# A change to a kernel

A Trainium2 kernel in raw Bass. Each change is traced through the code before it is run; then its result is given, and at the end why.

## The inputs

From the reference program:

~~~python
D_MODEL = 1024
BATCH = 1
SEQ = 1024
DEPTH = 2
GRID_W = 64
CTX_LEN = 256
HEAD_DIM = 64
ROPE_THETA = 10000.0
EPS = 1e-6
ATTN_SCALE = HEAD_DIM ** -0.5
Q_BLOCK = 128
ATT_WIDTH = D_MODEL // 2
ATT_HEADS = ATT_WIDTH // HEAD_DIM
ATT_KV_HEADS = ATT_HEADS // 4
ATT_GROUP = ATT_HEADS // ATT_KV_HEADS
ATT_KV_WIDTH = ATT_KV_HEADS * HEAD_DIM
POOL_WINDOWS = (2, 4, 8, 16)
POOL_WIDTH = D_MODEL // 4
POOL_GROUP_DIM = POOL_WIDTH // len(POOL_WINDOWS)
NA_WIDTH = D_MODEL // 4
NA_HEADS = NA_WIDTH // HEAD_DIM
NA_KH_MAX = 8
NA_KW = 16
MIX_WIDTH = ATT_WIDTH + POOL_WIDTH + NA_WIDTH
IN_SPLITS = (ATT_WIDTH, ATT_KV_WIDTH, ATT_KV_WIDTH, ATT_WIDTH,
             POOL_WIDTH, POOL_WIDTH,
             NA_WIDTH, NA_WIDTH, NA_WIDTH, NA_WIDTH)
IN_OFFSETS = tuple(int(o) for o in np.cumsum((0,) + IN_SPLITS))
IN_WIDTH = IN_OFFSETS[-1]
SPLIT_POINTS = IN_OFFSETS[1:-1]
DEPTH_2 = 1
CHUNK = 64
PLE_DIM = 256
FOX_HEADS = 8
FOX_HEAD_DIM = 64
RWKV_HEADS = 8
DECAY_LORA = 64
def setup_inputs(seed=0):
    out = dict(first_inputs(seed))
    for name, value in second_inputs(seed + 1).items():
        if name != "x":
            out[name + "_2"] = value
    return out
def setup_inputs(seed=0):
    import zlib
    import numpy as np
    out = dict(_drawn_inputs(seed))
    spreads = {}
    factors = {'att_q_gain': 8.0,
     'att_k_gain': 8.0,
     'pool_scale': 3.705,
     'na_q_gain': 8.0,
     'na_k_gain': 8.0,
     'na_rpb': 8.0,
     'k_k_2': 3.84,
     'gn_g_2': 4.255,
     'gn_b_2': 22.029,
     'g_ple_2': 200.0,
     'g_ffn_2': 3.304,
     'conv_b_2': 3.218,
     'p_2': 8.0,
     'w_ple_gate_2': 8.0,
     'w_ple_up_2': 8.0}
    for name, (base, spread) in spreads.items():
        noise = np.random.default_rng([zlib.crc32(name.encode()), seed]).standard_normal(out[name].shape)
        drawn = base * np.exp(spread * noise) if base else spread * noise
        out[name] = __import__('jax').numpy.asarray(drawn.astype(out[name].dtype))
    for name, factor in factors.items():
        out[name] = (out[name] * factor).astype(out[name].dtype)
    return out
~~~

## The kernel

This version passes the check below. Parts that the changes do not touch are left out, as marked.

~~~python
from contextlib import ExitStack
import concourse.bass as bass
import numpy as np
from concourse import mybir
ACT = mybir.ActivationFunctionType
ALU = mybir.AluOpType
AX_X = mybir.AxisListType.X
F32 = mybir.dt.float32
F32R = mybir.dt.float32r
P = 128
D = 1024
KD = D // P
SEQ = 1024
# ... lines 14 to 19 left out
BANK = 512
# ... lines 21 to 49 left out
    half = 16
# ... lines 51 to 67 left out
    i, tt = np.arange(P)[:, None] % CHUNK, np.arange(CHUNK)[None]
# ... lines 69 to 77 left out
    for part in (0, C_LOW):
        minus_row[part:part + heads] = np.kron(-np.eye(heads), np.ones((1, P)))
    pick = np.zeros((P, NORM_TILES, 2 * NORM_TILES), np.float32)
    spread = np.zeros((2 * NORM_TILES, NORM_TILES, P), np.float32)
# ... lines 82 to 95 left out
    def __init__(self, eng, sem):
        self.eng, self.sem, self.n = eng, sem, 0
# ... lines 98 to 101 left out
class Program:
    def __init__(self, nc, ins, out, stack):
        self.nc, self.ins, self.out, self.stack = nc, ins, out, stack
        self.acc = stack.enter_context(nc.psum_tensor("acc", [P, 2, 3 * BANK], F32))
        self.aux = stack.enter_context(nc.psum_tensor("aux", [P, 2, BANK], F32))
        self.names = 0
        self.semaphores = []
    def sbuf(self, st, name, shape, dtype=F32, side="left"):
        self.names += 1
        return st.enter_context(self.nc.sbuf_tensor(f"{name}_{self.names}", shape, dtype, side=side))
# ... lines 112 to 115 left out
    def pair(self, st, name, shape, side="left"):
        return (self.sbuf(st, name + "_hi", shape, F32R, side), self.sbuf(st, name + "_lo", shape, F32R, side))
    def sem(self, name):
        self.names += 1
        self.semaphores.append(self.nc.alloc_semaphore(f"{name}_{self.names}"))
        return self.semaphores[-1]
# ... lines 122 to 125 left out
def keep_busy(pg, bank, times):
    for _ in range(times):
        pg.nc.tensor.matmul(bank[:, 0:P], pg.dense[:], pg.dense[:], start=True, stop=True)
# ... lines 129 to 138 left out
def full(ap):
    return ap.bitcast(F32)
class Weights:
    def __init__(self, pg, st, nk, ahead=None):
# ... lines 143 to 150 left out
        self.rounded, self.parted = pg.sem("weights_rounded"), pg.sem("weights_parted")
        self.first_rounded = pg.sem("first_weights_rounded")
        self.half = nk // 2
        self.half_loaded, self.half_parted = pg.sem("half_loaded"), pg.sem("half_parted")
class Ahead:
    def __init__(self, pg, st, nk, tiles):
        self.pg, self.tiles = pg, tiles
        self.raw = pg.sbuf(st, "weights", [P, 2, nk, P])
        self.hi, self.lo = pg.pair(st, "weights", [P, 2, nk, P])
    def begin(self):
        self.loaded = [self.pg.sem("ahead_loaded") for _ in range(2)]
        self.rounded, self.parted = self.pg.sem("ahead_rounded"), self.pg.sem("ahead_parted")
    def fetch(self, queue):
        for b in range(2):
            queue.dma_start(self.raw[:, b], self.tiles(b)).then_inc(self.loaded[b], 16)
    def high(self, act, b):
        act.wait_ge(self.loaded[b], 16)
        self.pg.nc.scalar.copy(self.hi[:, b], self.raw[:, b]).then_inc(self.rounded, 1)
# ... lines 169 to 176 left out
        first = tile_of(0, 0)
# ... lines 178 to 195 left out
    for j, (b, ks, loaded, parted) in enumerate(pieces):
# ... lines 197 to 203 left out
    for b, halves in ((0, (w.half_loaded, w.loaded[0])), (1, (w.loaded[1],))):
        for half in halves:
# ... lines 206 to 226 left out
def multiply(pg, pe, w, rhs, acc, chunks, nk, acc_ready, acc_free, n, turns=1, maker=None, beside=None):
# ... lines 228 to 230 left out
        hi, lo = rhs[b] if turns == 2 else rhs
# ... lines 232 to 256 left out
        for c0, cn in chunks:
# ... lines 258 to 287 left out
def flat(ap):
    return ap.rearrange("p a n -> p (a n)")
def gemm_store(pg, w_of, n, rhs, z, chunks, nk=KD, func=None, loads=()):
# ... lines 291 to 320 left out
def gemm_residual(pg, cn, w_of, n, rhs, x, parts, nk, store=None, squares=None, maker_in=None, beside_in=None, x_source=None, ahead=None):
# ... lines 322 to 326 left out
        maker = maker_in(st) if maker_in else None
# ... lines 328 to 430 left out
    def __init__(self, pg, cn, x, h, gain, u, rstd_all):
        self.pg, self.cn, self.x, self.h, self.gain, self.u, self.rstd_all = pg, cn, x, h, gain, u, rstd_all
        self.spread = pg.sem("x_spread")
        self.kept, self.scaled, self.rounded = pg.sem("x_rstd"), pg.sem("x_scaled"), pg.sem("x_rounded")
        self.even_parted, self.odd_parted = pg.sem("even_parted"), pg.sem("odd_parted")
# ... lines 436 to 439 left out
    def ready(self, pe, k):
        if k % 2:
            pe.wait_ge(self.odd_parted, k // 2 + 1)
        else:
            pe.wait_ge(self.even_parted, k // 2 + 1)
    def tensor(self, pe):
        nc, pg = self.pg.nc, self.pg
# ... lines 447 to 452 left out
        nc, pg = self.pg.nc, self.pg
        hi, lo = self.h
# ... lines 455 to 460 left out
    def gpsimd(self, pool):
        hi, lo = self.h
        for k in range(1, KD, 2):
            pool.wait_ge(self.rounded, k + 1)
            self.pg.nc.gpsimd.tensor_tensor(lo[:, k, :], self.u[1], full(hi[:, k, :]), ALU.subtract).then_inc(self.odd_parted, 1)
    def vector(self, dve):
        nc = self.pg.nc
        hi, lo = self.h
# ... lines 469 to 479 left out
def part_tiles(pg, tiles, dst, loads=()):
    nc = pg.nc
    hi, lo = dst
    rounded, parted = pg.sem("rounded"), pg.sem("parted")
# ... lines 484 to 503 left out
    nc, I = pg.nc, pg.ins
# ... lines 505 to 510 left out
        spread = pg.sbuf(st, "spread", [2 * NORM_TILES, NORM_TILES, P])
# ... lines 512 to 596 left out
    def __init__(self, q, maxima, blocks, v, k=None, keys=None, bias=None):
        self.q, self.k, self.keys, self.maxima, self.blocks, self.v, self.bias = q, k, keys, maxima, blocks, v, bias
def pair_attention(pg, cn, pairs, q_cols, totals, ring, first_idle, beside=None, mask=None, parts=None):
# ... lines 600 to 613 left out
    for b, (first, last, p, q0, qn) in enumerate(blocks):
# ... lines 615 to 621 left out
    for b, (first, last, p, q0, qn) in enumerate(blocks):
# ... lines 623 to 632 left out
        first, last, p, q0, qn = blocks[b]
# ... lines 634 to 659 left out
        whole = exps[blocks[blk][0] + 1][6] == 0
# ... lines 661 to 684 left out
        scored, exp_done, added = pg.sem("scored"), pg.sem("exp_done"), pg.sem("added")
        pool_added, dve_added = pg.sem("pool_added"), pg.sem("dve_added")
        out_copied, summed, inverted = pg.sem("out_copied"), pg.sem("summed"), pg.sem("inverted")
        spread, divided = pg.sem("spread"), pg.sem("divided")
        first_copied, part_rounded, parted = pg.sem("first_copied"), pg.sem("part_rounded"), pg.sem("parted")
        part_after, part_last = {}, []
        for b, (first, last, p, q0, qn) in enumerate(blocks if parts else ()):
# ... lines 692 to 696 left out
        halves = (slice(0, HD), slice(HD, P))
# ... lines 698 to 955 left out
    nc, I = pg.nc, pg.ins
# ... lines 957 to 971 left out
        cleared, masks_loaded = pg.sem("diagonals_cleared"), pg.sem("masks_loaded")
        placed = [pg.sem("diagonals_loaded") for _ in range(NA_HEADS)]
        flipped, masked, filled, own = pg.sem("flipped"), pg.sem("masked"), pg.sem("filled"), pg.sem("fill_made")
        turned, copied, rounded, rest_cleared = pg.sem("turned"), pg.sem("turn_copied"), pg.sem("keys_rounded"), pg.sem("rest_cleared")
# ... lines 976 to 1076 left out
    groups, by_dve, by_act, before = [], [], [], [0]
    for i, (p, qb, pieces, bias, tiles) in enumerate(units):
        for first in (0, 4):
# ... lines 1080 to 1089 left out
        ctx_max, neg_max, sums, inv_sums = (pg.sbuf(st, k, [P, 2, 2]) for k in ("ctx_max", "neg_max", "sums", "inv_sums"))
        banks = [pg.aux[:, 0, :]] + [pg.acc[:, b, 2 * BANK:] for b in range(2)]
# ... lines 1092 to 1174 left out
                def copy(t):
                    i, hh, first, m = groups[t]
                    dve.wait_ge(turned, t + 1)
                    if i >= 2:
                        dve.wait_ge(out_ready, i - 1)
                    nc.vector.tensor_copy(probs_t[:, i % 2, hh, first:first + m], banks[t % 3][:, 0:m * P].rearrange("p (a n) -> p a n", n=P)).then_inc(dve_copied, 1)
# ... lines 1181 to 1205 left out
                def copy(t):
                    i, hh, first, m = groups[t]
                    act.wait_ge(turned, t + 1)
                    if i >= 2:
                        act.wait_ge(out_ready, i - 1)
                    nc.scalar.copy(probs_t[:, i % 2, hh, first:first + m], banks[t % 3][:, 0:m * P].rearrange("p (a n) -> p a n", n=P)).then_inc(act_copied, 1)
# ... lines 1212 to 1244 left out
    def __init__(self, pg, cn, rows, l, mod, given, groups, slots, banks):
        self.pg, self.cn, self.rows, self.l, self.mod, self.groups, self.slots, self.banks = pg, cn, rows, l, mod, groups, slots, banks
        self.act_c, bias, gain, self.gains = given
        self.bias, self.gain = bias[:, l], gain[:, l]
        self.loaded = [pg.sem("weights_loaded") for _ in slots]
        self.acc_ready, self.copied, self.turned, self.added = pg.sem("mod_ready"), pg.sem("row_copied"), pg.sem("rows_turned"), pg.sem("mod_added")
        self.own = pg.sem("gains_made")
    def fetch(self, queue, i):
        n = len(self.slots)
        if i >= n:
            queue.wait_ge(self.acc_ready, i - n + 1)
        first = 4 * self.groups[i]
        tiles = self.pg.ins["w_mod"][self.l, first:first + 4].rearrange("t p k n -> p t k n")
        queue.dma_start(self.slots[i % n], tiles).then_inc(self.loaded[i % n], 16)
# ... lines 1259 to 1276 left out
        first = 4 * self.groups[i]
# ... lines 1278 to 1282 left out
        step = Counter(dve, self.own)
# ... lines 1284 to 1287 left out
    nc, I = pg.nc, pg.ins
    act_c, bias, gain, gains = given
    total, squares, _, rstd_all = scratch
    raw, w_hi, w_lo = weights
# ... lines 1292 to 1295 left out
    spread, kept = pg.sem("x_spread"), pg.sem("x_rstd")
# ... lines 1297 to 1299 left out
        slots = pg.sbuf(st, "weights", [P, 4, 4, KD, P])
# ... lines 1301 to 1381 left out
class Pooling:
    def __init__(self, pg, st, l, z, out, parts):
        self.pg, self.l, self.z, self.out = pg, l, z, out
        self.parts, first = [], POOL_PAD
# ... lines 1386 to 1394 left out
        self.loaded, self.own, self.cleared, self.pooled = pg.sem("pool_loaded"), pg.sem("pool_step"), pg.sem("weights_cleared"), pg.sem("pooled")
        self.plan = [("clear", 0, 0), ("clear", 1, 0)]
        for tile in range(2):
            self.plan += [("copy", tile, part) for part in range(len(parts))]
# ... lines 1399 to 1402 left out
        I, l = self.pg.ins, self.l
# ... lines 1404 to 1411 left out
        self.step = Counter(pool, self.own)
    def advance(self, pool, first, last):
        g, z, step = self.pg.nc.gpsimd, self.z, self.step
        for kind, tile, i in self.plan[first:last]:
# ... lines 1416 to 1431 left out
            else:
# ... lines 1433 to 1437 left out
                else:
                    done = g.tensor_tensor(z[:, tile, s0:s0 + n], mid, z[:, tile, s0:s0 + n], ALU.subtract)
# ... lines 1440 to 1452 left out
    nc, I = pg.nc, pg.ins
# ... lines 1454 to 1462 left out
    for j, (t, dst, cs) in enumerate(tiles):
# ... lines 1464 to 1468 left out
        gain = (0 if j < 4 else 1) if j < 6 else (2 if j < 8 else 3)
# ... lines 1470 to 1501 left out
        raw, w_hi, w_lo = weights
        gains = pg.sbuf(st, "gains", [P, 4])
        ones = pg.ones[:].to_broadcast([P, KD * P]).rearrange("p (k n) -> p k n", n=P)
        hi, lo = h
        stage, sq, cos, sin, rstd, turned, level, free = spare
        u, rstd_all = free[2:]
        loaded = [pg.sem("weights_loaded") for _ in range(2)]
        rounded, parted, small = pg.sem("weights_rounded"), pg.sem("weights_parted"), pg.sem("operands_loaded")
        acc_ready, kept, gains_ready = pg.sem("acc_ready"), pg.sem("chunk_kept"), pg.sem("gains_ready")
# ... lines 1511 to 1525 left out
                def fetch(j):
                    sp.dma_start(raw[:, j % 2], I["w_in"][l, tiles[j][0]]).then_inc(loaded[j % 2], 16)
# ... lines 1528 to 1696 left out
    def __init__(self, pg, tiles, dst, gate, gates_dram, loads):
        self.pg, self.tiles, self.h, self.gates_dram, self.loads = pg, tiles, dst, gates_dram, loads
        self.n, self.gate, self.ring = len(tiles), gate, gate.shape[1]
        self.gate_loaded = [pg.sem("gate_loaded") for _ in range(self.ring)]
        self.loaded, self.gated, self.rounded = pg.sem("operands_loaded"), pg.sem("gated"), pg.sem("rounded")
        self.even_parted, self.odd_parted = pg.sem("even_parted"), pg.sem("odd_parted")
# ... lines 1703 to 1716 left out
    def ready(self, pe, k):
        if k % 2:
            pe.wait_ge(self.odd_parted, k // 2 + 1)
        else:
            pe.wait_ge(self.even_parted, k // 2 + 1)
# ... lines 1722 to 1728 left out
    def gpsimd(self, pool):
        hi, lo = self.h
        for k in range(1, self.n, 2):
            cols = slice(0, self.tiles[k].shape[-1])
            pool.wait_ge(self.rounded, k + 1)
            self.pg.nc.gpsimd.tensor_tensor(lo[:, k, cols], self.tiles[k], full(hi[:, k, cols]), ALU.subtract).then_inc(self.odd_parted, 1)
# ... lines 1735 to 1743 left out
def first_block(pg, cn, x_dram, arena):
    nc, I = pg.nc, pg.ins
    gates_dram = nc.dram_tensor("mixer_gates", (P, KD, TOK), F32, kind="Internal").ap()
# ... lines 1747 to 2018 left out
def branches(pg, cn, x, names, cols, conv, ops, tail, end_decay, minus_c, drams):
# ... lines 2020 to 2081 left out
    with ExitStack() as st:
# ... lines 2083 to 2112 left out
        scaled, own = pg.sem("scaled"), pg.sem("dve_step")
# ... lines 2114 to 2128 left out
        with nc.Block() as block:
            @block.sync
            def _(sp):
                def fetch(j):
                    sp.dma_start(raw_w[:, j % 2], I[kinds[j][1]][kinds[j][2]]).then_inc(loaded[j % 2], 16)
# ... lines 2134 to 2280 left out
            def _(act):
                step = Counter(act, act_step)
# ... lines 2283 to 2375 left out
            def _(dve):
                step = Counter(dve, own)
                tt, stt = nc.vector.tensor_tensor, nc.vector.scalar_tensor_tensor
# ... lines 2379 to 2461 left out
def rwkv_scan(pg, cn, z, a_in, b_in, end_decay, tail):
# ... lines 2463 to 2499 left out
    with ExitStack() as st:
# ... lines 2501 to 2517 left out
        loaded, made = pg.sem("masks_loaded"), pg.sem("inner_made")
# ... lines 2519 to 2523 left out
        halves = (slice(0, CHUNK), slice(CHUNK, P))
# ... lines 2525 to 2530 left out
        with nc.Block() as block:
# ... lines 2532 to 2671 left out
            def _(dve):
                step = Counter(dve, own)
                tt = nc.vector.tensor_tensor
# ... lines 2675 to 2776 left out
def rwkv_finish(pg, cn, z, cols, y, bonus_dram, parts, loads, minus_row, causal, c_parts):
# ... lines 2778 to 2780 left out
    with ExitStack() as st:
# ... lines 2782 to 2790 left out
        var_ready, std_ready, inverted, spread = pg.sem("var_ready"), pg.sem("std_ready"), pg.sem("inverted"), pg.sem("spread")
        scaled, with_bonus, done = pg.sem("scaled"), pg.sem("with_bonus"), pg.sem("tile_done")
# ... lines 2793 to 2795 left out
        with nc.Block() as block:
# ... lines 2797 to 2872 left out
            def _(dve):
                tt, stt = nc.vector.tensor_tensor, nc.vector.scalar_tensor_tensor
# ... lines 2875 to 2887 left out
                for p in range(R_TILES):
# ... lines 2889 to 2895 left out
                    tt(bonus[:, p, :], bonus[:, p, :], flat(pg.aux[:]), ALU.mult).then_inc(done, 1)
# ... lines 2897 to 2901 left out
LEFT = ("A11", "S2", "A12", "S1", "S3", "S4", "A22")
RIGHT = ("B11", "T2", "B21", "T1", "T3", "B22", "T4")
# ... lines 2904 to 2911 stand in the diff
    def fetch(self, queue, i, tiles):
        n = len(self.raws)
        for dst, tile in zip(self.raws[i % n], tiles):
            queue.dma_start(dst, tile).then_inc(self.loaded[i % n], 16)
    def block(self, i, o):
        first, second = self.raws[i % len(self.raws)]
        name = LEFT[o]
        if name[0] == "S":
            return self.sums[:, int(name[1]) - 1]
# ... lines 2921 to 2924 left out
    def add(self, pool, i):
        tt = self.pg.nc.gpsimd.tensor_tensor
        first, second = self.raws[i % len(self.raws)]
# ... lines 2928 to 2930 left out
        if i:
            pool.wait_ge(self.parted, SEVEN * i)
        tt(s1, a21, a22, ALU.add).then_inc(self.summed, 1)
        pool.wait_ge(self.summed, 4 * i + 1)
        tt(s2, s1, a11, ALU.subtract).then_inc(self.summed, 1)
        tt(s3, a11, a21, ALU.subtract).then_inc(self.summed, 1)
        pool.wait_ge(self.summed, 4 * i + 2)
        tt(s4, a12, s2, ALU.subtract).then_inc(self.summed, 1)
# ... lines 2939 to 2944 stand in the diff
            self.wait_loaded(act, i)
        self.pg.nc.scalar.copy(self.hi[:, o], self.block(i, o)).then_inc(self.rounded, 1)
    def low(self, pool, i, o):
# ... lines 2948 to 2962 stand in the diff
            for t in range(BANK // P):
# ... lines 2964 to 3019 stand in the diff
        self.first, self.level, self.other = held
        self.first_kept, self.bank_free = pg.sem("first_kept"), pg.sem("bank_free")
    def wait_bank(self, pe, i, o):
        if o == 0:
            pe.wait_ge(self.first_kept, i)
        else:
            pe.wait_ge(self.bank_free, (SEVEN - 1) * (i - 1) + o)
    def keep_first(self, act, i):
        act.wait_ge(self.made, SEVEN * i + 1)
        if i:
            act.wait_ge(self.bank_free, (SEVEN - 1) * (i - 1) + 2)
        self.pg.nc.scalar.copy(self.first, self.banks[0]).then_inc(self.first_kept, 1)
    def step(self, dve, i, o, dst):
        tt = self.pg.nc.vector.tensor_tensor
# ... lines 3034 to 3048 left out
        elif o == 5:
            op = tt(dst[1], self.other, bank, ALU.add)
        else:
            dve.wait_ge(self.bank_free, (SEVEN - 1) * i + 4)
            op = tt(dst[2], self.level, bank, ALU.add)
        op.then_inc(self.bank_free, 1)
def feed_forward(pg, cn, x, x_dram, g_dram, conv, conv_b, gain):
    nc, I = pg.nc, pg.ins
    w_up, w_down = I["w_up_2"], I["w_down_2"]
# ... lines 3058 to 3064 stand in the diff
        whole, operand_lo = pg.alike(st, "operand_lo", shape)
        operands = (operand_hi, operand_lo)
        shape = [P, SEVEN, HALF, P]
        plain, w_hi = pg.alike(st, "weights_hi", shape)
        w_parts = (w_hi, pg.sbuf(st, "weights_lo", shape, F32R))
# ... lines 3070 to 3091 stand in the diff
        g_rounded, g_parted = pg.sem("g_rounded"), pg.sem("g_parted")
        d_loaded, d_rounded, d_parted = [pg.sem("down_loaded") for _ in range(2)], pg.sem("down_rounded"), pg.sem("down_parted")
# ... lines 3094 to 3097 left out
        up_tiles = lambda i: [w_up[t] for t in (i, i + FF_TILES)]
        def wait_slot(eng, t):
            if t < n_slots:
                eng.wait_ge(w.made, SEVEN * final + t // 2 + 1)
            else:
                eng.wait_ge(d_made, KD * (1 if t - n_slots < parts[0][1] else 2))
# ... lines 3104 to 3112 stand in the diff
                def down_weights(q):
                    p0, n, t = jobs[q]
                    if q >= 2:
# ... lines 3116 to 3155 stand in the diff
                def three(out, o, j, start, stop):
                    nc.tensor.matmul(out, w.hi[:, o, j, :], operands[0][:, o, j, :], start=start, stop=False)
# ... lines 3158 to 3176 stand in the diff
                for q, (p0, n, t) in enumerate(jobs):
                    b = q % 2
# ... lines 3179 to 3185 stand in the diff
                        for k in range(n):
                            if t == 0 and c0 == 0:
                                pe.wait_ge(g_parted, p0 + k + 1)
                            out, s, at = pg.acc[:, b, c0:c0 + cols], (p0 + k) % n_slots, slice(c0, c0 + cols)
                            nc.tensor.matmul(out, d_hi[:, b, k, :], slots[0][:, s, at], start=(k == 0), stop=False)
                            nc.tensor.matmul(out, d_hi[:, b, k, :], slots[1][:, s, at], start=False, stop=False)
                            mm = nc.tensor.matmul(out, d_lo[:, b, k, :], slots[0][:, s, at], start=False, stop=(k == n - 1))
                    mm.then_inc(d_made, 1)
                keep_busy(pg, pg.aux[:, 1], 10)
                pe.wait_ge(sq_added, KD - 1)
                for t in range(SEQ // P):
                    mm = nc.tensor.matmul(pg.aux[:, 0, t:t + 1], total[:, t * P:(t + 1) * P], cn["mean"][:, 0:1], start=True, stop=True)
# ... lines 3198 to 3209 stand in the diff
                    if q < 2:
                        pool.wait_ge(w.made, SEVEN * final + 2 * q + 2)
                    else:
                        pool.wait_ge(d_made, q - 1)
                    nc.gpsimd.tensor_tensor(d_hi[:, b, 0:n], raw_w[:, b, 0:n], ones[:, 0:n], ALU.mult).then_inc(d_rounded, 1)
                    pool.wait_ge(d_rounded, q + 1)
                    nc.gpsimd.tensor_tensor(d_lo[:, b, 0:n], raw_w[:, b, 0:n], full(d_hi[:, b, 0:n]), ALU.subtract).then_inc(d_parted, 1)
            @block.scalar
            def _(act):
# ... lines 3219 to 3250 stand in the diff
                    act.wait_ge(x_added, len(jobs) - KD + t + 1)
                    if t >= 3:
                        act.wait_ge(sq_added, t - 2)
                    nc.scalar.activation(ring[t % 2] if t else total, x[:, t, 0:SEQ], ACT.Square).then_inc(sq_ready, 1)
                act.wait_ge(mean_ready, 1)
                nc.scalar.activation(pg.rstd[:, 0:SEQ // P], pg.aux[:, 0, 0:SEQ // P], ACT.Sqrt, bias=cn["eps"][:]).then_inc(rms_ready, 1)
# ... lines 3257 to 3282 stand in the diff
                        stt(out, raw[t][:, 0:SEQ], col(conv[0]), out, ALU.mult, ALU.add).then_inc(conv_done, 1)
                        dve.wait_ge(conv_done, 4 * i + 2 * t + 1)
                        stt(out, raw[t][:, 2:SEQ + 2], col(conv[2]), out, ALU.mult, ALU.add).then_inc(conv_done, 1)
# ... lines 3286 to 3291 stand in the diff
                        part_g(s)
                    dve.wait_ge(d_made, q + 1)
                    if p0 == 0:
                        dve.wait_ge(x_loaded[t], 16)
                    stt(x[:, t, :], pg.acc[:, q % 2, 0:SEQ], 1.0, x[:, t, :], ALU.mult, ALU.add).then_inc(x_added, 1)
# ... lines 3297 to 3302 left out
def second_block(pg, cn, x_dram, names, cols, conv, minus_c, end_decay, arena, hold):
# ... lines 3304 to 3308 left out
    with ExitStack() as st:
        gain = lambda name: (lambda k: cols[name][:, k:k + 1])
# ... lines 3311 to 3345 left out
def scale_columns(pg, cols, by):
    scaled = pg.sem("scaled")
# ... lines 3348 to 3352 left out
def build(nc, ins, out):
    with ExitStack() as stack:
# ... lines 3355 to 3361 left out
        made = pg.sem("constants_made")
# ... lines 3363 to 3422 left out
def kernel(**inputs):
# ... lines 3424 to 3436 left out
    ins = {name: nc.dram_tensor(f"in_{name}", a.shape, mybir.dt.from_np(a.dtype), kind="ExternalInput").ap()
# ... lines 3438 to 3442 left out
~~~

## The check

Each version is built for the chip and then run in the instruction-level simulator with its race detector on. The run must end, and the outputs must be finite and agree with the reference within bounds. A version can fail by a data race, a semaphore race, a deadlock, NaN or inf, wrong values, a read of memory that it has not written, or a refusal by the build. The simulator fills memory that was never written with NaN and refuses most reads of bytes that still belong to an earlier tile. The race detector takes semaphore waits and drains, with what follows from them, as order. Queue order serves between TensorE's matmuls and transposes, except in the row-tile case below; on another engine it does not order a compute instruction's write after an earlier compute instruction's read, whatever the distance. It also counts as data races, when nothing orders them, two engines on one PSUM bank and 32-partition quadrant, reads included; two matmuls from different row tiles of one tiling mode into one bank and quadrant; and two Pool instructions in which different Q7 cores both read or both write the same 16 partitions, the cores being counted from each operand's start partition. A wait on an engine's compute instruction covers its earlier compute instructions. Most reads of SBUF or PSUM bytes last written under another tensor's name are refused, padding included.

## Change 1, to the kernel above

~~~diff
--- before.py
+++ after.py
@@ -2904,8 +2904,8 @@
 SEVEN = len(LEFT)
 HALF = KD // 2
 class SevenWeights:
-    def __init__(self, pg, hi, lo, sums, raws):
-        self.pg, self.hi, self.lo, self.sums, self.raws = pg, hi, lo, sums, raws
+    def __init__(self, pg, hi, lo, sums, raws, first_made, n_clear):
+        self.pg, self.hi, self.lo, self.sums, self.raws, self.first_made, self.n_clear = pg, hi, lo, sums, raws, first_made, n_clear
         self.loaded = [pg.sem("pair_loaded") for _ in raws]
         self.summed, self.rounded, self.parted = pg.sem("weight_sums"), pg.sem("weights_rounded"), pg.sem("weights_parted")
         self.made = pg.sem("products_made")
@@ -2939,6 +2939,8 @@
     def high(self, act, i, o):
         if i:
             act.wait_ge(self.made, SEVEN * (i - 1) + o + 1)
+        elif o >= self.n_clear:
+            act.wait_ge(self.first_made, 2)
         if LEFT[o][0] == "S":
             act.wait_ge(self.summed, 4 * i + int(LEFT[o][1]))
         else:
@@ -2948,15 +2950,22 @@
         pool.wait_ge(self.rounded, SEVEN * i + o + 1)
         self.pg.nc.gpsimd.tensor_tensor(self.lo[:, o], self.block(i, o), full(self.hi[:, o]), ALU.subtract).then_inc(self.parted, 1)
 class SevenNorm:
-    def __init__(self, pg, cn, x, operands, gain, second, rstd_all):
-        self.pg, self.cn, self.x, self.gain, self.second, self.rstd_all = pg, cn, x, gain, second, rstd_all
+    def __init__(self, pg, cn, x, operands, gain, kept_sum, first_made):
+        self.pg, self.cn, self.x, self.gain, self.kept_sum, self.first_made = pg, cn, x, gain, kept_sum, first_made
         self.hi, self.lo, self.whole = operands
-        self.spread, self.kept = pg.sem("x_spread"), pg.sem("x_rstd")
-        self.scaled, self.added, self.rounded = pg.sem("x_scaled"), pg.sem("x_sums"), pg.sem("x_rounded")
-        self.dve_parted, self.pool_parted = pg.sem("parted_by_dve"), pg.sem("parted_by_pool")
-        self.round_order = [RIGHT.index(name) for name in ("B11", "B21", "B22", "T1", "T3", "T2", "T4")]
-        self.by_dve = [RIGHT.index(name) for name in ("B11", "B21", "B22")]
-        self.by_pool = [RIGHT.index(name) for name in ("T1", "T3", "T2", "T4")]
+        self.spread, self.scaled, self.rounded = pg.sem("x_spread"), pg.sem("x_scaled"), pg.sem("x_rounded")
+        self.even_parted, self.odd_parted = pg.sem("even_parted"), pg.sem("odd_parted")
+        self.added, self.sum_rounded, self.sum_parted = pg.sem("x_sums"), pg.sem("sums_rounded"), pg.sem("sums_parted")
+        self.sums = [RIGHT.index(name) for name in ("T2", "T1", "T3", "T4")]
+        self.added_as = {"T1": 1, "T2": 2, "T3": 3, "T4": 4}
+    def halves(self, part, k):
+        first = slice(0, SEVEN, SEVEN - 1) if k < HALF else slice(2, 6, 3)
+        return part[:, first, k % HALF, :]
+    def half(self, part, k, c):
+        o = ((0, SEVEN - 1) if k < HALF else (2, 5))[c]
+        return part[:, o, k % HALF, :]
+    def tile(self, k):
+        return self.x[:, k, :].rearrange("p (c n) -> p c n", c=2)
     def tensor(self, pe):
         nc, pg = self.pg.nc, self.pg
         for c in range(2):
@@ -2964,56 +2973,54 @@
                 mm = nc.tensor.matmul(pg.aux[:, c, t * P:(t + 1) * P], pg.rstd[:, 4 * c + t:4 * c + t + 1].to_broadcast([P, P]),
                                       self.cn["ident"][:], start=True, stop=True)
             mm.then_inc(self.spread, 1)
-    def ready(self, pe, j, o):
-        if o in self.by_dve:
-            pe.wait_ge(self.dve_parted, len(self.by_dve) * j + self.by_dve.index(o) + 1)
+    def ready(self, pe, k):
+        if k % 2:
+            pe.wait_ge(self.odd_parted, k // 2 + 1)
         else:
-            pe.wait_ge(self.pool_parted, len(self.by_pool) * j + self.by_pool.index(o) + 1)
+            pe.wait_ge(self.even_parted, k // 2 + 1)
     def scalar(self, act):
+        for k in range(KD):
+            act.wait_ge(self.scaled, k + 1)
+            self.pg.nc.scalar.copy(self.halves(self.hi, k), self.tile(k)).then_inc(self.rounded, 1)
+    def round_sum(self, act, i):
+        o = self.sums[i]
+        act.wait_ge(self.added, self.added_as[RIGHT[o]])
+        if i == 3:
+            act.wait_ge(self.first_made, 2)
+        self.pg.nc.scalar.copy(self.hi[:, o], self.kept_sum if i == 3 else self.whole[:, o]).then_inc(self.sum_rounded, 1)
+    def gpsimd(self, pool):
+        for k in range(1, KD, 2):
+            pool.wait_ge(self.rounded, k + 1)
+            self.pg.nc.gpsimd.tensor_tensor(self.halves(self.lo, k), self.tile(k), full(self.halves(self.hi, k)), ALU.subtract).then_inc(self.odd_parted, 1)
+    def vector(self, dve):
         nc, pg = self.pg.nc, self.pg
-        for c in range(2):
-            act.wait_ge(self.spread, c + 1)
-            nc.scalar.copy(self.rstd_all[:, c * BANK:(c + 1) * BANK], pg.aux[:, c, :]).then_inc(self.kept, 1)
-        for j in range(HALF):
-            for o in self.round_order:
-                if RIGHT[o][0] == "B":
-                    act.wait_ge(self.scaled, 4 * j + {"B11": 1, "B21": 3, "B22": 4}[RIGHT[o]])
-                else:
-                    act.wait_ge(self.added, 4 * j + {"T1": 1, "T3": 2, "T2": 3, "T4": 4}[RIGHT[o]])
-                nc.scalar.copy(self.hi[:, o, j, :], self.whole[:, o, j, :]).then_inc(self.rounded, 1)
-    def wait_rounded(self, eng, j, o):
-        eng.wait_ge(self.rounded, SEVEN * j + self.round_order.index(o) + 1)
-    def vector(self, dve):
-        nc = self.pg.nc
-        stt, tt = nc.vector.scalar_tensor_tensor, nc.vector.tensor_tensor
-        parts = (slice(0, BANK), slice(BANK, SEQ))
-        dve.wait_ge(self.kept, 2)
-        for j in range(HALF):
-            b11, t2, b21, t1, t3, b22, t4 = (self.whole[:, o, j, :] for o in range(SEVEN))
-            b12 = self.second
-            for dst, k, c in ((b11, j, 0), (b12, j, 1), (b21, j + HALF, 0), (b22, j + HALF, 1)):
-                if dst is b12 and j:
-                    dve.wait_ge(self.added, 4 * j - 2)
-                stt(dst, self.x[:, k, parts[c]], self.gain(k), self.rstd_all[:, parts[c]], ALU.mult, ALU.mult).then_inc(self.scaled, 1)
-            dve.wait_ge(self.scaled, 4 * j + 2)
-            tt(t1, b12, b11, ALU.subtract).then_inc(self.added, 1)
-            dve.wait_ge(self.scaled, 4 * j + 4)
-            tt(t3, b22, b12, ALU.subtract).then_inc(self.added, 1)
-            dve.wait_ge(self.added, 4 * j + 1)
-            tt(t2, b22, t1, ALU.subtract).then_inc(self.added, 1)
-            dve.wait_ge(self.added, 4 * j + 3)
-            tt(t4, b21, t2, ALU.subtract).then_inc(self.added, 1)
-            dve.wait_ge(self.added, 4 * j + 4)
-            for o in self.by_dve:
-                self.wait_rounded(dve, j, o)
-                tt(self.lo[:, o, j, :], self.whole[:, o, j, :], full(self.hi[:, o, j, :]), ALU.subtract).then_inc(self.dve_parted, 1)
-    def gpsimd(self, pool):
-        for j in range(HALF):
-            for o in self.by_pool:
-                self.wait_rounded(pool, j, o)
-                pool.wait_ge(self.added, 4 * j + {"T1": 3, "T3": 2, "T2": 4, "T4": 4}[RIGHT[o]])
-                self.pg.nc.gpsimd.tensor_tensor(self.lo[:, o, j, :], self.whole[:, o, j, :], full(self.hi[:, o, j, :]),
-                                                ALU.subtract).then_inc(self.pool_parted, 1)
+        dve.wait_ge(self.spread, 2)
+        for k in range(KD):
+            tile = self.x[:, k, :]
+            nc.vector.scalar_tensor_tensor(tile, tile, self.gain(k), flat(pg.aux[:]), ALU.mult, ALU.mult).then_inc(self.scaled, 1)
+            if k % 2:
+                dve.wait_ge(self.rounded, k)
+                nc.vector.tensor_tensor(self.halves(self.lo, k - 1), self.tile(k - 1), full(self.halves(self.hi, k - 1)), ALU.subtract).then_inc(self.even_parted, 1)
+    def part_sum(self, dve, i):
+        o = self.sums[i]
+        dve.wait_ge(self.sum_rounded, i + 1)
+        self.pg.nc.vector.tensor_tensor(self.lo[:, o], self.kept_sum if i == 3 else self.whole[:, o], full(self.hi[:, o]), ALU.subtract).then_inc(self.sum_parted, 1)
+    def sums_by_vector(self, dve):
+        tt = self.pg.nc.vector.tensor_tensor
+        b11, b12 = (self.x[:, 0:HALF, c * BANK:(c + 1) * BANK] for c in range(2))
+        b21, b22 = (self.x[:, HALF:KD, c * BANK:(c + 1) * BANK] for c in range(2))
+        t2, t1, t3 = (self.whole[:, o] for o in self.sums[:3])
+        dve.wait_ge(self.scaled, KD)
+        tt(t1, b12, b11, ALU.subtract).then_inc(self.added, 1)
+        dve.wait_ge(self.added, 1)
+        tt(t2, b22, t1, ALU.subtract).then_inc(self.added, 1)
+        tt(t3, b22, b12, ALU.subtract).then_inc(self.added, 1)
+        dve.wait_ge(self.added, 3)
+        dve.wait_ge(self.odd_parted, HALF // 2)
+        tt(self.kept_sum, b21, t2, ALU.subtract).then_inc(self.added, 1)
+        dve.wait_ge(self.added, 4)
+        for i in range(3):
+            self.part_sum(dve, i)
 class SevenSums:
     def __init__(self, pg, made, banks, held):
         self.pg, self.made, self.banks = pg, made, banks
@@ -3058,7 +3065,8 @@
     parts = [(0, 7), (7, 7), (14, 8)]
     jobs = [(p0, n, t) for p0, n in parts for t in range(KD)]
     n_up, tail = FF_TILES, parts[-1][0]
-    final = n_up - 1
+    n_pairs = n_up - 1
+    final = n_pairs - 1
     with ExitStack() as st:
         shape = [P, SEVEN, HALF, BANK]
         operand_hi = pg.sbuf(st, "operand_hi", shape, F32R)
@@ -3070,22 +3078,27 @@
         sums = pg.sbuf(st, "weight_sums", [P, 4, HALF, P])
         raw_w = pg.sbuf(st, "weights", [P, 2, KD, P])
         held = pg.sbuf(st, "held", [P, 3, BANK])
-        more = pg.sbuf(st, "more", [P, SEQ])
-        second = more[:, 0:BANK]
+        more = [pg.sbuf(st, "more", [P, SEQ]) for _ in range(2)]
         x_flat = x[:].rearrange("p k n -> p (k n)")
-        raws = [(raw_w[:, 0], raw_w[:, 1]), tuple(x[:, k, :].rearrange("p (k n) -> p k n", n=P) for k in (0, HALF))]
-        raw = [x_flat[:, SEQ + t * (2 + SEQ):SEQ + (t + 1) * (2 + SEQ)] for t in range(2)]
-        u, u_gate = [x[:, 5, :], x[:, 6, :]], x[:, 7, :]
+        raws = [(raw_w[:, 0], raw_w[:, 1]), tuple(x[:, k, :].rearrange("p (k n) -> p k n", n=P) for k in (0, 1))]
+        raw = [x_flat[:, HALF * SEQ + t * (2 + SEQ):HALF * SEQ + (t + 1) * (2 + SEQ)] for t in range(2)]
+        u, u_gate = [more[0][:], x[:, KD - 1, :]], more[1][:]
+        kept_sum = x_flat[:, 2 * SEQ:4 * SEQ].rearrange("p (j n) -> p j n", n=BANK)
         slots = [op[:].rearrange("p o j n -> p (o j n)").rearrange("p (s n) -> p s n", n=SEQ) for op in operands]
         n_slots = 2 * SEVEN
         d_hi, d_lo = (part[:].rearrange("p o j n -> p (o j n)")[:, 0:2 * KD * P].rearrange("p (b k n) -> p b k n", b=2, n=P) for part in w_parts)
-        stage = sums[:].rearrange("p s j n -> p (s j n)").rearrange("p (b n) -> p b n", n=SEQ)
+        f_hi, f_lo = (part[:].rearrange("p o j n -> p (o j n)")[:, 3 * HALF * P:].rearrange("p (b k n) -> p b k n", b=2, n=P) for part in w_parts)
+        sums_flat = sums[:].rearrange("p s j n -> p (s j n)")
+        stage = [sums_flat[:, 0:SEQ], sums_flat[:, SEQ:]]
         total = plain[:].rearrange("p o j n -> p (o j n)")[:, 2 * KD * P:2 * KD * P + SEQ]
-        ring = [held[:].rearrange("p a n -> p (a n)")[:, 0:SEQ], more[:]]
+        ring = [held[:].rearrange("p a n -> p (a n)")[:, 0:SEQ], more[1][:]]
         ones = pg.ones[:].to_broadcast([P, KD * P]).rearrange("p (k n) -> p k n", n=P)
         banks = [pg.acc[:, b // 3, b % 3 * BANK:(b % 3 + 1) * BANK] for b in range(6)] + [pg.aux[:, 1, :]]
-        w = SevenWeights(pg, w_parts[0], w_parts[1], sums, raws)
-        maker = SevenNorm(pg, cn, x, (operand_hi, operand_lo, whole), gain, second, held[:].rearrange("p a n -> p (a n)")[:, 0:SEQ])
+        first_banks = [(banks[2], banks[3]), (banks[4], banks[5])]
+        first_loaded, first_rounded, first_parted = [pg.sem("first_loaded") for _ in range(2)], pg.sem("first_rounded"), pg.sem("first_parted")
+        first_made, first_copied = pg.sem("first_made"), pg.sem("first_copied")
+        w = SevenWeights(pg, w_parts[0], w_parts[1], sums, raws, first_made, 3)
+        maker = SevenNorm(pg, cn, x, (operand_hi, operand_lo, whole), gain, kept_sum, first_made)
         post = SevenSums(pg, w.made, banks, [held[:, a, :] for a in range(3)])
         tapped, cleared, conv_done, gelu_done, gated = pg.sem("tapped"), pg.sem("cleared"), pg.sem("conv_done"), pg.sem("gelu_done"), pg.sem("gated")
         g_stored, g_loaded = [pg.sem("g_stored") for _ in range(2)], [pg.sem("g_loaded") for _ in range(2)]
@@ -3104,9 +3117,12 @@
         with nc.Block() as block:
             @block.sync
             def _(sp):
-                w.fetch(sp, 0, up_tiles(0))
-                sp.wait_ge(maker.scaled, 4)
-                w.fetch(sp, 1, up_tiles(1))
+                for b, tile in enumerate(up_tiles(0)):
+                    sp.dma_start(raw_w[:, b], tile).then_inc(first_loaded[b], 16)
+                sp.wait_ge(first_parted, 2)
+                w.fetch(sp, 0, up_tiles(1))
+                sp.wait_ge(maker.added, 4)
+                w.fetch(sp, 1, up_tiles(2))
                 def store(i):
                     sp.wait_ge(gated, i + 1)
                     sp.dma_start(g_dram[:, i, :], u[i % 2]).then_inc(g_stored[i % 2], 16)
@@ -3116,40 +3132,42 @@
                         sp.wait_ge(d_parted, q - 1)
                     sp.dma_start(raw_w[:, q % 2, 0:n], w_down[t, :, p0:p0 + n, :]).then_inc(d_loaded[q % 2], 16)
                 def fetch_g(t):
-                    if t == 0:
-                        sp.wait_ge(w.parted, SEVEN * n_up)
-                    elif t >= 2:
+                    if t >= 2:
                         sp.wait_ge(g_parted, t - 1)
                     sp.wait_ge(g_stored[t % 2], 16 * (t // 2 + 1))
-                    sp.dma_start(stage[:, t % 2], g_dram[:, t, :]).then_inc(g_loaded[t % 2], 16)
+                    sp.dma_start(stage[t % 2], g_dram[:, t, :]).then_inc(g_loaded[t % 2], 16)
                 def fetch_x(k):
                     sp.dma_start(x[:, k, :], x_dram[:, k, :]).then_inc(x_loaded[k], 16)
-                for i in range(n_up - 1):
-                    if i + 2 < n_up:
+                for i in range(n_up - 2):
+                    if i + 2 < n_pairs:
                         sp.wait_ge(w.parted, SEVEN * (i + 1))
-                        w.fetch(sp, i + 2, up_tiles(i + 2))
+                        w.fetch(sp, i + 2, up_tiles(i + 3))
                     store(i)
-                sp.wait_ge(w.parted, SEVEN * (n_up - 1))
+                sp.wait_ge(w.parted, SEVEN * n_pairs)
                 down_weights(0)
                 down_weights(1)
-                for t in range(7):
+                fetch_g(0)
+                fetch_g(1)
+                store(n_up - 2)
+                for t in range(2, 7):
                     fetch_g(t)
-                    if t == 1:
-                        fetch_x(0)
-                        fetch_x(HALF)
-                store(final)
-                sp.wait_ge(conv_done, 4 * n_up)
-                for k in (1, 2, 3):
-                    fetch_x(k)
-                for t in (final - 1, final):
-                    sp.wait_ge(g_stored[t % 2], 16 * (t // 2 + 1))
-                for k in (5, 6, 7):
-                    fetch_x(k)
+                fetch_x(0)
+                fetch_x(1)
+                down_weights(2)
+                store(n_up - 1)
                 fetch_g(7)
                 fetch_g(8)
-                for q in range(2, len(jobs)):
+                fetch_x(2)
+                fetch_x(3)
+                down_weights(3)
+                sp.wait_ge(conv_done, 4 * n_up)
+                for q in range(4, len(jobs)):
+                    if q < KD:
+                        fetch_x(q)
                     for t in {4: (9, 10), 5: (11, 12), 6: (13, 14), 7: (15,), 12: (16, 17), 13: (18, 19), 14: (20, 21)}.get(q, ()):
                         fetch_g(t)
+                    if q == KD - 1:
+                        sp.wait_ge(g_stored[(n_up - 1) % 2], 16 * ((n_up - 1) // 2 + 1))
                     down_weights(q)
             @block.tensor
             def _(pe):
@@ -3158,19 +3176,30 @@
                     nc.tensor.matmul(out, w.hi[:, o, j, :], operands[1][:, o, j, :], start=False, stop=False)
                     return nc.tensor.matmul(out, w.lo[:, o, j, :], operands[0][:, o, j, :], start=False, stop=stop)
                 maker.tensor(pe)
-                keep_busy(pg, pg.acc[:, 0], 40)
-                pe.wait_ge(w.parted, SEVEN)
-                pe.wait_ge(maker.kept, 2)
-                for j in range(HALF):
-                    for o in range(SEVEN) if j == HALF - 1 else maker.by_dve + maker.by_pool:
-                        maker.ready(pe, j, o)
-                        mm = three(banks[o], o, j, j == 0, j == HALF - 1)
-                        if j == HALF - 1:
-                            mm.then_inc(w.made, 1)
-                for i in range(1, n_up):
+                keep_busy(pg, pg.acc[:, 0], 22)
+                pe.wait_ge(first_parted, 2)
+                for k in range(KD):
+                    maker.ready(pe, k)
+                    for b in range(2):
+                        for c in range(2):
+                            out, hi, lo = first_banks[b][c], maker.half(operand_hi, k, c), maker.half(operand_lo, k, c)
+                            nc.tensor.matmul(out, f_hi[:, b, k, :], hi, start=(k == 0), stop=False)
+                            nc.tensor.matmul(out, f_hi[:, b, k, :], lo, start=False, stop=False)
+                            mm = nc.tensor.matmul(out, f_lo[:, b, k, :], hi, start=False, stop=(k == KD - 1))
+                        if k == KD - 1:
+                            mm.then_inc(first_made, 1)
+                for i in range(n_pairs):
                     for o in range(SEVEN):
                         pe.wait_ge(w.parted, SEVEN * i + o + 1)
-                        post.wait_bank(pe, i, o)
+                        if i:
+                            post.wait_bank(pe, i, o)
+                        else:
+                            if 2 <= o < 6:
+                                pe.wait_ge(first_copied, o // 2)
+                            if o in maker.sums:
+                                pe.wait_ge(maker.sum_parted, maker.sums.index(o) + 1)
+                            if o == 6:
+                                pe.wait_ge(maker.scaled, KD)
                         for j in range(HALF):
                             mm = three(banks[o], o, j, j == 0, j == HALF - 1)
                         mm.then_inc(w.made, 1)
@@ -3179,7 +3208,7 @@
                     if q >= 2:
                         pe.wait_ge(x_added, q - 1)
                     else:
-                        pe.wait_ge(post.first_kept, n_up)
+                        pe.wait_ge(post.first_kept, n_pairs)
                         pe.wait_ge(post.bank_free, (SEVEN - 1) * final + (1, 4)[q])
                     pe.wait_ge(d_parted, q + 1)
                     for c0, cols in MAIN:
@@ -3198,12 +3227,14 @@
                 mm.then_inc(mean_ready, 1)
             @block.gpsimd
             def _(pool):
-                for i in range(n_up):
+                for b in range(2):
+                    pool.wait_ge(first_rounded, b + 1)
+                    nc.gpsimd.tensor_tensor(f_lo[:, b], raw_w[:, b], full(f_hi[:, b]), ALU.subtract).then_inc(first_parted, 1)
+                maker.gpsimd(pool)
+                for i in range(n_pairs):
                     w.add(pool, i)
                     for o in range(SEVEN):
                         w.low(pool, i, o)
-                    if i == 0:
-                        maker.gpsimd(pool)
                 for q, (p0, n, t) in enumerate(jobs):
                     b = q % 2
                     pool.wait_ge(d_loaded[b], 16 * (q // 2) + 16)
@@ -3219,32 +3250,58 @@
                 def round_g(t):
                     act.wait_ge(g_loaded[t % 2], 16 * (t // 2) + 16)
                     wait_slot(act, t)
-                    nc.scalar.copy(slots[0][:, t % n_slots, :], stage[:, t % 2]).then_inc(g_rounded, 1)
+                    nc.scalar.copy(slots[0][:, t % n_slots, :], stage[t % 2]).then_inc(g_rounded, 1)
                 def tap(i, t):
                     col = lambda ap: ap[:, i + t * FF_TILES:i + t * FF_TILES + 1]
-                    act.wait_ge(post.bank_free, (SEVEN - 1) * i + (5, 6)[t])
                     if i == 0:
                         act.wait_ge(cleared, 2)
+                        act.wait_ge(first_copied, 2)
+                    else:
+                        act.wait_ge(post.bank_free, (SEVEN - 1) * (i - 1) + (5, 6)[t])
                     if t == 0 and i >= 2:
                         act.wait_ge(g_stored[i % 2], 16 * (i // 2))
                     if t == 1 and i >= 1:
                         act.wait_ge(gated, i)
                     nc.scalar.activation((u[i % 2], u_gate)[t], raw[t][:, 1:SEQ + 1], ACT.Identity, scale=col(conv[1]), bias=col(conv_b)).then_inc(tapped, 1)
-                for o in range(SEVEN):
-                    w.high(act, 0, o)
+                def gelu(i):
+                    act.wait_ge(conv_done, 4 * i + 2)
+                    nc.scalar.activation(u[i % 2], u[i % 2], ACT.Gelu_apprx_tanh).then_inc(gelu_done, 1)
+                for b in range(2):
+                    act.wait_ge(first_loaded[b], 16)
+                    nc.scalar.copy(f_hi[:, b], raw_w[:, b]).then_inc(first_rounded, 1)
                 maker.scalar(act)
-                for i in range(n_up):
-                    post.keep_first(act, i)
+                w.high(act, 0, 0)
+                maker.round_sum(act, 0)
+                w.high(act, 0, 1)
+                w.high(act, 0, 2)
+                maker.round_sum(act, 1)
+                maker.round_sum(act, 2)
+                act.wait_ge(first_made, 2)
+                act.wait_ge(maker.added, 4)
+                for b in range(2):
+                    for c in range(2):
+                        copied = nc.scalar.copy(raw[b][:, 2 + c * BANK:2 + (c + 1) * BANK], first_banks[b][c])
+                    copied.then_inc(first_copied, 1)
+                    w.high(act, 0, 3 + b)
+                maker.round_sum(act, 3)
+                w.high(act, 0, 5)
+                w.high(act, 0, 6)
+                tap(0, 0)
+                tap(0, 1)
+                post.keep_first(act, 0)
+                gelu(0)
+                for i in range(n_pairs):
+                    if i:
+                        post.keep_first(act, i)
                     for o in range(SEVEN):
                         if o == SEVEN - 1:
-                            tap(i, 0)
+                            tap(i + 1, 0)
                         if i < final:
                             w.high(act, i + 1, o)
                         else:
                             round_g(o)
-                    tap(i, 1)
-                    act.wait_ge(conv_done, 4 * i + 2)
-                    nc.scalar.activation(u[i % 2], u[i % 2], ACT.Gelu_apprx_tanh).then_inc(gelu_done, 1)
+                    tap(i + 1, 1)
+                    gelu(i + 1)
                 for t in range(SEVEN, FF_TILES):
                     round_g(t)
                 for t in range(KD):
@@ -3257,26 +3314,19 @@
             @block.vector
             def _(dve):
                 maker.vector(dve)
+                maker.sums_by_vector(dve)
                 stt = nc.vector.scalar_tensor_tensor
                 for t in range(2):
                     nc.vector.memset(raw[t][:, 0:2], 0.0).then_inc(cleared, 1)
-                dve.wait_ge(cleared, 2)
                 def part_g(t):
                     dve.wait_ge(g_rounded, t + 1)
-                    nc.vector.tensor_tensor(slots[1][:, t % n_slots, :], stage[:, t % 2], full(slots[0][:, t % n_slots, :]), ALU.subtract).then_inc(g_parted, 1)
+                    nc.vector.tensor_tensor(slots[1][:, t % n_slots, :], stage[t % 2], full(slots[0][:, t % n_slots, :]), ALU.subtract).then_inc(g_parted, 1)
                 def add_squares(t):
                     dve.wait_ge(sq_ready, t + 1)
                     if t >= 2:
                         dve.wait_ge(sq_added, t - 1)
                     nc.vector.tensor_tensor(total, total, ring[t % 2], ALU.add).then_inc(sq_added, 1)
-                for i in range(n_up):
-                    dst = [raw[t][:, 2 + c * BANK:2 + (c + 1) * BANK] for t in range(2) for c in range(2)]
-                    for o in range(1, SEVEN):
-                        post.step(dve, i, o, dst)
-                        if i == final:
-                            for t in {1: (0, 1), 2: (2,), 3: (3,), 4: (4,), 5: (5,), 6: (6,)}[o]:
-                                part_g(t)
-                    dve.wait_ge(post.bank_free, (SEVEN - 1) * (i + 1))
+                def convolve(i):
                     for t, out in enumerate((u[i % 2], u_gate)):
                         col = lambda ap: ap[:, i + t * FF_TILES:i + t * FF_TILES + 1]
                         dve.wait_ge(tapped, 2 * i + t + 1)
@@ -3286,6 +3336,17 @@
                     dve.wait_ge(conv_done, 4 * i + 4)
                     dve.wait_ge(gelu_done, i + 1)
                     nc.vector.tensor_tensor(u[i % 2], u[i % 2], u_gate, ALU.mult).then_inc(gated, 1)
+                dst = [raw[t][:, 2 + c * BANK:2 + (c + 1) * BANK] for t in range(2) for c in range(2)]
+                maker.part_sum(dve, 3)
+                convolve(0)
+                for i in range(n_pairs):
+                    for o in range(1, SEVEN):
+                        post.step(dve, i, o, dst)
+                        if i == final:
+                            for t in {1: (0, 1), 2: (2,), 3: (3,), 4: (4,), 5: (5,), 6: (6,)}[o]:
+                                part_g(t)
+                    dve.wait_ge(post.bank_free, (SEVEN - 1) * (i + 1))
+                    convolve(i + 1)
                 dve.wait_ge(gated, n_up)
                 for q, (p0, n, t) in enumerate(jobs):
                     for s in {0: (7, 8), 1: (9, 10), 2: (11, 12), 3: (13,), 8: (14, 15), 9: (16, 17), 10: (18, 19), 11: (20,), 16: (21,)}.get(q, ()):
~~~

### Trace

1. The hunks in order.
 - `SevenWeights`: gains `first_made` and `n_clear`; `high` waits `first_made` 2 for o >= 3 in pair 0.
 - `SevenNorm`: scales `x` in place from `aux`; splits B tiles by `halves`; forms T1 to T4 in `whole` and `kept_sum`; new semaphores `even_parted`, `odd_parted`, `sum_rounded`, `sum_parted`.
 - Setup: 21 pairs; `more` becomes two [P, SEQ] buffers; `raws[1]`, `raw`, `u`, `u_gate`, `kept_sum`, `f_hi`/`f_lo`, `stage` and `first_banks` are re-laid.
 - SP: a first fetch into `raw_w`, shifted tile numbers, reordered tail.
 - PE: a direct product for up tile 0, then pairs, with new waits for pair 0.
 - Pool, ACT and DVE: reordered starts, `tap`/`gelu`/`convolve` shifted by one.

2. Layout. `x_flat` offsets in elements: `raws[1]` covers 0..2047 (tiles 0, 1), `kept_sum` 2048..4095 (tiles 2, 3), `raw` 4096..6147 (tiles 4, 5 and four columns of 6), and `u[1]` is `x[:, KD - 1, :]`, tile 7. `u[0]` and `u_gate` are `more`. These are disjoint. `f_hi` starts at 3*4*128 = 1536 and runs 2048 elements to 3584, exactly o = 3..6, matching `n_clear` = 3. The growth is 4 KiB per partition; the total cannot be formed from the printed lines.

3. `halves`. k < 4 gives `slice(0, 7, 6)`, slots 0 and 6; k >= 4 gives `slice(2, 6, 3)`, slots 2 and 5. B12 sits in the T4 slot for a while. Could T4 overwrite it early? `round_sum` with i == 3 waits `first_made` 2, and `part_sum(3)` waits `sum_rounded` 4. `first_made` reaches 2 on the last matmul of k = 7, b = 1, so both overwrites come after every read.

4. Scaling and parts. DVE waits `spread` 2, then writes tile k from `x` (SBUF) and `flat(pg.aux[:])` (PSUM), one PSUM tensor input, which is legal. For odd k it waits `rounded` k, which covers tiles 0..k-1. Pool waits `rounded` k+1. The in-place read-after-write on DVE is carried by `scaled`, then `rounded`.

5. Is `kept_sum` written over live readers? Tiles 2 and 3 are read by ACT (`rounded` 7 was waited at k = 7), by Pool (`odd_parted` 2 is waited), and by DVE itself (`added` 3 is waited). The write is ordered. `w.fetch(sp, 1, ...)` into tiles 0 and 1 waits `added` 4, which inherits these waits.

6. The memset of `raw[1][:, 0:2]` touches tile 5, which Pool reads as `odd_parted` 3, while DVE directly waits only 2. `part_sum(1)` waits `sum_rounded` 2; ACT reaches it after `w.high(act, 0, 1)`, S2, which waits `summed` 2; Pool issues that add after `maker.gpsimd(pool)`. The Pool reads are therefore covered. The removed `dve.wait_ge(cleared, 2)` is replaced through `tap(0, 0)`, which waits `cleared` 2, and DVE's wait on `tapped` 1.

7. PSUM. The first products use banks 2..5; ACT copies them after `first_made` 2 and `added` 4. PE at o = 2, 3 waits `first_copied` 1 and at o = 4, 5 waits 2. o = 6 is `aux[:, 1]`, guarded by `maker.scaled` KD. Banks 0 and 1 had only `keep_busy`. No bank conflict arises here.

8. Deadlock at the start? ACT runs rounds of tile 0, norm rounds, A11, T2, S2, A12, T1, T3, then waits `first_made` 2. PE needs `first_parted` 2 and both parted counts 4, none of which depends on ACT's later work. Pool's `low(0, 3)` waits `rounded` 4, which ACT gives after `first_copied`. DVE's `part_sum(3)` then `convolve(0)` need round_sum 3 and the taps, all earlier in ACT than `gelu(0)`. No cycle.

9. Middle trip, i = 5. `tap(6, 0)` waits `bank_free` 6*5+5 and `g_stored[0]` 48, the stores of tiles 0, 2, 4. `tap(6, 1)` waits `gated` 6. `convolve(6)` ends with waits on `conv_done` 28 and `gelu_done` 7, so the next pair's steps write `raw` after its readers.

10. Last pair, i = 20. SP waits `w.parted` 147, issues down weights 0 and 1, `fetch_g(0)`, `fetch_g(1)`, and `store(20)`, needing `gated` 21 from the loop trip i = 19. `fetch_g(2)`..`(6)` wait `g_parted` 1..5, which DVE supplies between steps 1 and 5. `tap(21, 0)` waits `bank_free` 125 and `g_stored[1]` 160, the ten odd stores 1..19. `down_weights(2)` waits `d_parted` 1, independent of `store(21)`. `store(n_up - 1)`, tile 21, waits `gated` 22. The order is free of cycles.

11. Refetching `x`. Tiles 0 to 3 are dead by then. Tiles 4 to 6 wait `conv_done` 88. Tile 7 is `u[1]`, and tile 21 is odd, so `store(21)` is `sp.dma_start(g_dram[:, i, :], u[i % 2])`, a DMA that reads all of tile 7. What orders `fetch_x(7)` after that read?

12. The loop at q = 7 runs `if q < KD: fetch_x(q)` first, then `fetch_g(15)`, and only then `sp.wait_ge(g_stored[(n_up - 1) % 2], ...)`, for 16*11 = 176. The wait stands behind the write it would guard; it precedes only `down_weights(7)`, which writes `raw_w`.

13. Another route to 176? Before `fetch_x(7)`, SP's waits on `g_stored[1]` go up to t = 13, 16*7 = 112. ACT's largest is 160, in `tap(21, 0)`. `conv_done`, `d_parted` and `g_parted` on tiles up to about 12 come from engines that never observed store 21. `fetch_g(21)`, which does wait 176, is at q = 14. The removed code waited on `g_stored` for the last two tiles before `fetch_x` of 5, 6 and 7; that order is gone.

14. Does the shared SP queue help? Both DMAs are issued there, but the Trainium skill's DMA page says nothing orders DMAs across the 16 engines and gives the completion semaphore as the author's ordering. The check's text says nothing of queue order between two DMAs. The read of `u[1]` by store 21 and the write of `x[:, 7, :]` stay unordered, even though the gap in time is large.

15. Remaining places. `ring[1]` is `more[1]`, used after `gated` 22, which DVE waits before the jobs. `wait_slot` and the PE tail use `final` = 20 and `n_pairs` consistently. Nothing earlier fails.

16. Forecast: one fault stands, the reload of tile 7 against the store of the last gated tile. It is present on every schedule as a missing order, so a race report is expected even if the values come out right.

Verdict before the run: it fails with a data race (chance of passing: 10 in 100).

### Result

The version passed the check. It also gave the right result on a Trainium2 chip.

## Why change 1 passed

A near version failed with a data race:

~~~text
RaceCondition: Single-core race (core 0)
WRITE(weights_597) without proper synchronization with prior op READ(weights_597) which is Pool instruction #976, but this WRITE is only synchronized with Pool instructions through #971. The current op is SDMA packets on HWDGE queue of SP (qSPDynamicHW) engines 0,1,2,3,4,5,6,7,8,9,10,11,12,13,14,15 (#402 on engine 0).
Prior Instruction I-32692 :  PL TensorTensor wait:S[weights_rounded_610]>=141 out=[dt.float32r@weights_lo_595_set:[[3584, 128], [1, 512]]] in=[dt.float32@weights_597_set:[[2048, 128], [1, 512]], dt.float32@weights_hi_594_set:[[3584, 128], [1, 512]]] op=AluOpType.subtract  update:S[weights_parted_611]++1
[cut]
~~~

From that version to this one:

~~~diff
--- before.py
+++ after.py
@@ -3133,7 +3133,5 @@
                     sp.dma_start(raw_w[:, q % 2, 0:n], w_down[t, :, p0:p0 + n, :]).then_inc(d_loaded[q % 2], 16)
                 def fetch_g(t):
-                    if t == 0:
-                        sp.wait_ge(w.parted, SEVEN * n_pairs)
-                    elif t >= 2:
+                    if t >= 2:
                         sp.wait_ge(g_parted, t - 1)
                     sp.wait_ge(g_stored[t % 2], 16 * (t // 2 + 1))
@@ -3146,5 +3144,5 @@
                         w.fetch(sp, i + 2, up_tiles(i + 3))
                     store(i)
-                sp.wait_ge(w.parted, SEVEN * (n_pairs - 1))
+                sp.wait_ge(w.parted, SEVEN * n_pairs)
                 down_weights(0)
                 down_weights(1)
~~~

The easiest place to break is the handover of `raw_w` to the down weights. Pair 20, the last of 21, is even, so it reads `raws[0]`, which is `raw_w[:, 0]` and `raw_w[:, 1]`; Pool's `low` is its last Pool reader. `sp.wait_ge(w.parted, SEVEN * n_pairs)` asks for 147, all seven parts of pair 20, before `down_weights(0)`.

The near version waited for `SEVEN * (n_pairs - 1)`, 140, which ends with pair 19. Its message fits: Pool #971 is the last instruction covered, four adds of pair 20 follow, and #976 is `low` for o = 0, reading 512 elements of the weights buffer after `weights_rounded` 141. The SP DMA overwrote that buffer. The message names the pair; that its write is `down_weights(0)` is likely.

The reload of tile 7, feared in the trace, is ordered by a chain. `fetch_g(7)` follows `store(n_up - 1)` on SP, and both move 128 partitions, so both use 16 engines. The Trainium skill's DMA page says a semaphore increment lands only after every earlier write from that SDMA engine. `g_loaded`, `g_rounded` and `g_parted` carry this to SP's waits before `fetch_x(7)`. That the checker credits this chain is likely, inferred from the pass.

The trace in hindsight. Step 13 went wrong: it said the waits before `fetch_x(7)` "come from engines that never observed store 21". It looked only for a wait on `g_stored[1]` at 176. The printed order is `store(n_up - 1)`, `fetch_g(7)`, `fetch_g(8)`; then `fetch_g(9)` at q = 4 waits `g_parted` 8, which includes `part_g(7)`, hence the full `g_loaded` count of tile 7.

Step 14 cited the absence of order across engines but left out the same page's statements on one engine: a later completion means earlier reads have finished, and the increment is strongly ordered. With 16 engines in both DMAs, that covers all of store 21. Its conclusion that the read and the write stay unordered is therefore false, and so is step 16's forecast of a missing order on every schedule. Step 12's observation that the 176 wait stands after `fetch_x(7)` is correct but not a fault. The passing version has those lines.

Step 10 mentioned `w.parted` 147 without asking which reads of `raw_w` it protects, the risk the near version shows.

To carry over. When a buffer's reload seems to lack a wait on an earlier DMA, check whether a later DMA on the same queue and the same engines has a completion that the issuer observes through other semaphores. When a loop's trip count changes, recount the wait that hands its buffer on against the last trip's readers.
